# A change to a kernel

A Trainium2 kernel in Tile. Each change is traced through the code before it is run; then its result is given, and at the end why.

## The inputs

From the reference program:

~~~python
D_MODEL = 2048
BATCH = 1
SEQ = 512
DEPTH = 1
MEM_LEN = 256
DA_HEADS = 4
DA_HEAD_DIM = 128
DA_V_DIM = 2 * DA_HEAD_DIM
RET_HEADS = 4
RET_QK_DIM = 128
RET_V_DIM = 256
MIX_WIDTH = DA_HEADS * DA_V_DIM + RET_HEADS * RET_V_DIM
COL_SIZES = (
    DA_HEADS * 2 * DA_HEAD_DIM,
    DA_HEADS * 2 * DA_HEAD_DIM,
    DA_HEADS * DA_V_DIM,
    RET_HEADS * RET_QK_DIM,
    RET_HEADS * RET_QK_DIM,
    RET_HEADS * RET_V_DIM,
    RET_HEADS * RET_V_DIM,
)
IN_COLS = sum(COL_SIZES)
XATTN_HEADS = 4
XATTN_HEAD_DIM = D_MODEL // XATTN_HEADS
D_FF = ((8 * D_MODEL + 3 * 256 - 1) // (3 * 256)) * 256
BLOCK = 128
CHUNK = 128
NORM_EPS = 1e-6
NEG_INF = -1e30
kernel_name = "hybrid_diffattn_retention_block"
_drawn_inputs = setup_inputs
def setup_inputs(seed: int = 0) -> dict:
    key = jax.random.key(seed)
    ks = jax.random.split(key, 24)
    f32 = jnp.float32
    def w(k, shape, fan_in):
        return jax.random.normal(k, shape, f32) * fan_in ** -0.5
    def gain(k, shape):
        return 1.0 + 0.02 * jax.random.normal(k, shape, f32)
    return {
        "x": jax.random.normal(ks[0], (BATCH, SEQ, D_MODEL), f32),
        "mem": jax.random.normal(ks[1], (BATCH, MEM_LEN, D_MODEL), f32),
        "norm_mix_g": gain(ks[2], (DEPTH, D_MODEL)),
        "w_in": w(ks[3], (DEPTH, D_MODEL, IN_COLS), D_MODEL),
        "lambda_q1": 0.1 * jax.random.normal(ks[4], (DEPTH, DA_HEAD_DIM), f32),
        "lambda_k1": 0.1 * jax.random.normal(ks[5], (DEPTH, DA_HEAD_DIM), f32),
        "lambda_q2": 0.1 * jax.random.normal(ks[6], (DEPTH, DA_HEAD_DIM), f32),
        "lambda_k2": 0.1 * jax.random.normal(ks[7], (DEPTH, DA_HEAD_DIM), f32),
        "da_subln_g": gain(ks[8], (DEPTH, DA_V_DIM)),
        "w_o": w(ks[9], (DEPTH, MIX_WIDTH, D_MODEL), MIX_WIDTH),
        "norm_x_g": gain(ks[10], (DEPTH, D_MODEL)),
        "norm_mem_g": gain(ks[11], (DEPTH, D_MODEL)),
        "w_xq": w(ks[12], (DEPTH, D_MODEL, D_MODEL), D_MODEL),
        "w_xk": w(ks[13], (DEPTH, D_MODEL, D_MODEL), D_MODEL),
        "w_xv": w(ks[14], (DEPTH, D_MODEL, D_MODEL), D_MODEL),
        "w_xo": w(ks[15], (DEPTH, D_MODEL, D_MODEL), D_MODEL),
        "norm_ffn_g": gain(ks[16], (DEPTH, D_MODEL)),
        "w_gate": w(ks[17], (DEPTH, D_MODEL, D_FF), D_MODEL),
        "w_up": w(ks[18], (DEPTH, D_MODEL, D_FF), D_MODEL),
        "w_down": w(ks[19], (DEPTH, D_FF, D_MODEL), D_FF),
        "norm_f_g": gain(ks[20], (D_MODEL,)),
    }
def setup_inputs(seed=0):
    import zlib
    import numpy as np
    out = dict(_drawn_inputs(seed))
    spreads = {}
    factors = {'lambda_q1': 6.996,
     'da_subln_g': 5.815,
     'norm_x_g': 8.0,
     'norm_mem_g': 8.0,
     'norm_ffn_g': 4.615,
     'norm_f_g': 2.872}
    for name, (base, spread) in spreads.items():
        noise = np.random.default_rng([zlib.crc32(name.encode()), seed]).standard_normal(out[name].shape)
        drawn = base * np.exp(spread * noise) if base else spread * noise
        out[name] = __import__('jax').numpy.asarray(drawn.astype(out[name].dtype))
    for name, factor in factors.items():
        out[name] = (out[name] * factor).astype(out[name].dtype)
    return out
~~~

## The kernel

This version passes the check below.

~~~python
import math
from contextlib import ExitStack
import numpy as np
import concourse.bass as bass
import concourse.tile as tile
from concourse import mybir
from concourse.masks import make_identity
from concourse._compat import with_exitstack
F32 = mybir.dt.float32
F32R = mybir.dt.float32r
I32 = mybir.dt.int32
AF = mybir.ActivationFunctionType
ALU = mybir.AluOpType
AX = mybir.AxisListType
PSUM = bass.MemoryType.PSUM
DRAM = bass.MemoryType.DRAM
P = 128
D = 2048
KT = D // P
T = 512
NT = T // P
MEM = 256
MT = MEM // P
HEADS = 4
DFF = 5632
NB = DFF // 512
EPS = 1e-6
LAM_INIT = 0.8 - 0.6 * math.exp(-0.3 * 0)
C_DQ, C_DK, C_DV, C_RQ, C_RK, C_RV, C_RG = 0, 1024, 2048, 3072, 3584, 4096, 5120
SM = 128 ** -0.5
SX = 512 ** -0.5
LOADS_AHEAD = 5
SPLITS_AHEAD = 2
G_MIX, G_X, G_FFN, G_SUB, G_LAM = 0, 16, 32, 48, 50
NG = 54
def alibi_table():
    slopes = (2.0 ** (-8.0 * np.arange(1, HEADS + 1) / HEADS)).astype(np.float32)
    q = np.arange(P)[:, None]
    u = np.arange(T)[None, :]
    dist = q + (T - P) - u
    out = np.where(dist[None] >= 0, -slopes[:, None, None].astype(np.float64) * dist[None], -1e30)
    return (out / SM).astype(np.float32)
def decay_table():
    lg = np.log(1.0 - 2.0 ** (-5.0 - np.arange(HEADS))).astype(np.float32).astype(np.float64)
    j = np.arange(P)[:, None]
    t = np.arange(-P, T)[None, :]
    e = t - j
    out = np.where(e[None] >= 0, np.exp(lg[:, None, None] * np.maximum(e, 0)[None]), 0.0)
    return (out * SM).astype(np.float32)
@with_exitstack
def hybrid_block_kernel(ctx, tc, x, mem, norm_mix_g, w_in, lq1, lk1, lq2, lk2, subln_g, w_o, norm_x_g,
                        norm_mem_g, w_xq, w_xk, w_xv, w_xo, norm_ffn_g, w_gate, w_up, w_down, norm_f_g,
                        alibi, decay, out):
    nc = tc.nc
    x, mem, w_in, w_o = x[0], mem[0], w_in[0], w_o[0]
    w_xq, w_xk, w_xv, w_xo = w_xq[0], w_xk[0], w_xv[0], w_xo[0]
    w_gate, w_up, w_down, out = w_gate[0], w_up[0], w_down[0], out[0]
    ctx.enter_context(tc.manual_schedule())
    const = ctx.enter_context(tc.tile_pool(name="const", bufs=1))
    res = ctx.enter_context(tc.tile_pool(name="res", bufs=1))
    wp = ctx.enter_context(tc.tile_pool(name="wp", bufs=1))
    dram = ctx.enter_context(tc.tile_pool(name="dram", bufs=1, space=DRAM))
    ps_acc = ctx.enter_context(tc.tile_pool(name="ps_acc", bufs=4, space=PSUM))
    ps_aux = ctx.enter_context(tc.tile_pool(name="ps_aux", bufs=4, space=PSUM))
    def acc(name="acc"):
        return ps_acc.tile([P, 512], F32, tag="acc", name=name)
    def aux(name="aux"):
        return ps_aux.tile([P, 512], F32, tag="aux", name=name)
    phase = ExitStack()
    mp = phase.enter_context(tc.tile_pool(name="mp", bufs=1))
    ident = const.tile([P, P], F32, name="ident")
    make_identity(nc, ident)
    ones = const.tile([P, P], F32, name="ones")
    nc.vector.memset(ones, 1.0)
    gmrow = mp.tile([KT, P], F32, name="gmrow")
    nc.scalar.dma_start(out=gmrow, in_=norm_mem_g[0].rearrange("(k p) -> k p", p=P))
    grow = mp.tile([NG, P], F32, name="grow")
    for at, g in ((G_MIX, norm_mix_g), (G_X, norm_x_g), (G_FFN, norm_ffn_g)):
        nc.gpsimd.dma_start(out=grow[at:at + KT, :], in_=g[0].rearrange("(k p) -> k p", p=P))
    nc.gpsimd.dma_start(out=grow[G_SUB:G_SUB + 2, :], in_=subln_g[0].rearrange("(k p) -> k p", p=P))
    for n, v in enumerate((lq1, lk1, lq2, lk2)):
        nc.gpsimd.dma_start(out=grow[G_LAM + n:G_LAM + n + 1, :], in_=v)
    gm_ps = aux("gm_ps")
    nc.tensor.transpose(gm_ps[:, :KT], gmrow, ident[:KT, :KT])
    gm = const.tile([P, KT], F32, name="gm")
    nc.vector.tensor_copy(gm, gm_ps[:, :KT])
    gc = const.tile([P, NG], F32, name="gc")
    lam2 = const.tile([P, 2], F32, name="lam2")
    elam = const.tile([P, 2], F32, name="elam")
    lam = const.tile([P, 1], F32, name="lam")
    gsub = const.tile([P, 2], F32, name="gsub")
    def gains():
        g_ps = aux("g_ps")
        nc.tensor.transpose(g_ps[:, :NG], grow, ident[:NG, :NG])
        nc.vector.tensor_copy(gc, g_ps[:, :NG])
        for n in range(2):
            a = G_LAM + 2 * n
            nc.vector.tensor_tensor(out=lam2[:, n:n + 1], in0=gc[:, a:a + 1], in1=gc[:, a + 1:a + 2], op=ALU.mult)
        nc.vector.tensor_scalar(out=gsub, in0=gc[:, G_SUB:G_SUB + 2], scalar1=float(1.0 - LAM_INIT), scalar2=None,
                                op0=ALU.mult)
        yield
        l_ps = aux("l_ps")
        nc.tensor.matmul(l_ps[:, :2], ones, lam2, start=True, stop=True)
        nc.scalar.activation(elam, l_ps[:, :2], AF.Exp)
        nc.vector.scalar_tensor_tensor(out=lam, in0=elam[:, 0:1], scalar=float(LAM_INIT), in1=elam[:, 1:2],
                                       op0=ALU.add, op1=ALU.subtract)
    def tmp():
        return wp.tile([P, T], F32, tag="tmp", name="tmp", bufs=2)
    def split(hi, lo, src, scale=None):
        if scale is None:
            nc.scalar.copy(hi, src)
            nc.vector.tensor_tensor(out=lo, in0=src, in1=hi.bitcast(F32), op=ALU.subtract)
        else:
            nc.scalar.activation(hi, src, AF.Copy, scale=scale)
            nc.vector.scalar_tensor_tensor(out=lo, in0=src, scalar=scale, in1=hi.bitcast(F32),
                                           op0=ALU.mult, op1=ALU.subtract)
    def mm3(out_ap, lhs, rhs, first, last):
        (lh, ll), (rh, rl) = lhs, rhs
        nc.tensor.matmul(out_ap, lh, rh, start=first, stop=False)
        nc.tensor.matmul(out_ap, lh, rl, start=False, stop=False)
        nc.tensor.matmul(out_ap, ll, rh, start=False, stop=last)
    def rsqrt(dst, ss, n, pool):
        w = dst.shape[-1]
        v = pool.tile([P, w], F32, tag="rs_v", name="rs_v")
        nh = pool.tile([P, w], F32, tag="rs_h", name="rs_h")
        y = pool.tile([P, w], I32, tag="rs_y", name="rs_y")
        t = pool.tile([P, w], F32, tag="rs_t", name="rs_t")
        nc.vector.tensor_scalar(out=v, in0=ss, scalar1=1.0 / n, scalar2=EPS, op0=ALU.mult, op1=ALU.add)
        nc.vector.tensor_scalar(out=y, in0=v.bitcast(I32), scalar1=-0.5, scalar2=1597463007.0,
                                op0=ALU.mult, op1=ALU.add)
        nc.vector.tensor_scalar(out=nh, in0=v, scalar1=-0.5, scalar2=None, op0=ALU.mult)
        yf = y.bitcast(F32)
        for it in range(3):
            nc.vector.tensor_tensor(out=t, in0=yf, in1=yf, op=ALU.mult)
            nc.vector.tensor_tensor(out=t, in0=t, in1=nh, op=ALU.mult)
            nc.vector.scalar_tensor_tensor(out=dst if it == 2 else yf, in0=t, scalar=1.5, in1=yf,
                                           op0=ALU.add, op1=ALU.mult)
    def across(dst, cols, pool):
        b_ps = aux("b_ps")
        n = cols.shape[-1]
        for t in range(n):
            dg = pool.tile([P, P], F32, tag="diag", name="diag", bufs=2)
            nc.vector.tensor_scalar(out=dg, in0=ident, scalar1=cols[:, t:t + 1], scalar2=None, op0=ALU.mult)
            nc.tensor.matmul(b_ps[:, t * P:(t + 1) * P], ones, dg, start=True, stop=True)
        nc.vector.tensor_copy(dst, b_ps[:, :n * P])
    def token_sums(dst, sq):
        s_ps = aux("s_ps")
        n = dst.shape[-1]
        for t in range(n):
            nc.tensor.matmul(s_ps[:, t:t + 1], sq[:, t * P:(t + 1) * P], ones[:, 0:1], start=True, stop=True)
        nc.vector.tensor_copy(dst, s_ps[:, :n])
    plan = []
    raws, halves, side = {}, {}, []
    count = {"load": 0, "split": 0, "acc": 0}
    def load(i):
        raw = wp.tile([P, 1024], F32, tag="raw", name="raw", bufs=4)
        raws[i] = raw
        for view, src in plan[i]["src"](raw):
            nc.sync.dma_start(out=view, in_=src)
    def halve(i):
        raw = raws.pop(i)
        hi = wp.tile([P, 1024], F32R, tag="hi", name="hi", bufs=3)
        lo = wp.tile([P, 1024], F32R, tag="lo", name="lo", bufs=3)
        split(hi, lo, raw)
        halves[i] = (hi, lo)
    def step_side():
        for g in list(side):
            if next(g, "end") == "end":
                side.remove(g)
    def drain():
        while side:
            step_side()
    def load_more(upto):
        while count["load"] < min(upto, len(plan)):
            load(count["load"])
            count["load"] += 1
    def split_more(upto):
        while count["split"] < min(upto, len(plan)):
            halve(count["split"])
            count["split"] += 1
    def run_plan():
        for i, c in enumerate(plan):
            for f in c["early"]:
                f()
            load_more(i + LOADS_AHEAD)
            split_more(i + SPLITS_AHEAD)
            for f in c["before"]:
                f()
            c["use"](*halves.pop(i))
            if c["evac"] is not None:
                c["evac"]()
            step_side()
            if c["hook"] is not None:
                side.append(c["hook"]())
    def add(src, use, evac, hook):
        plan.append({"src": src, "use": use, "evac": evac, "hook": hook, "early": [], "before": []})
    def cols_chunk(w, k0, nk, *pieces):
        width = sum(n for _, n in pieces)
        def srcs(raw):
            v = raw.rearrange("p (k n) -> p k n", k=nk)
            at = 0
            for c0, n in pieces:
                yield v[:, :, at:at + n], w[k0:k0 + nk * P, c0:c0 + n].rearrange("(k p) n -> p k n", p=P)
                at += n
        assert nk * width == 1024
        return srcs
    def order(nk, nbanks, last):
        return [(a, b) for a in range(nbanks if last else nk) for b in range(nk if last else nbanks)]
    def feature_major(w, pieces, nk_total, rhs_of, n_moving, finish, hook=None, row0=0, bank=acc):
        width = sum(n for _, n in pieces)
        nk = 1024 // width
        nout = width // P
        banks = {}
        for k0 in range(0, nk_total, nk):
            last = k0 + nk >= nk_total
            def use(hi, lo, k0=k0, last=last):
                rhs = [rhs_of(k0 + kk) for kk in range(nk)]
                for a, b in order(nk, nout, last):
                    kk, o = (b, a) if last else (a, b)
                    if k0 == 0 and kk == 0:
                        banks[o] = bank(name="fm")
                    c = kk * width + o * P
                    mm3(banks[o][:, :n_moving], (hi[:, c:c + P], lo[:, c:c + P]), rhs[kk],
                        k0 + kk == 0, k0 + kk == nk_total - 1)
            add(cols_chunk(w, row0 + k0 * P, nk, *pieces), use,
                (lambda: [finish(o, banks[o]) for o in range(nout)]) if last else None, hook if last else None)
    def token_major(w, pieces, nk_total, lhs_of, ntok, finish, hook=None, row0=0):
        width = sum(n for _, n in pieces)
        nk = 1024 // width
        banks = {}
        for k0 in range(0, nk_total, nk):
            last = k0 + nk >= nk_total
            def use(hi, lo, k0=k0, last=last):
                for a, b in order(nk, ntok, last):
                    kk, t = (b, a) if last else (a, b)
                    if k0 == 0 and kk == 0:
                        banks[t] = acc(name="tm")
                    c = kk * width
                    mm3(banks[t][:, :width], lhs_of(k0 + kk, t), (hi[:, c:c + width], lo[:, c:c + width]),
                        k0 + kk == 0, k0 + kk == nk_total - 1)
            add(cols_chunk(w, row0 + k0 * P, nk, *pieces), use,
                (lambda: [finish(t, banks[t]) for t in range(ntok)]) if last else None, hook if last else None)
    xT = [res.tile([P, T], F32, name=f"xT{k}") for k in range(KT)]
    ah = [res.tile([P, T], F32R, name=f"ah{k}") for k in range(KT)]
    al = [res.tile([P, T], F32R, name=f"al{k}") for k in range(KT)]
    ssq = const.tile([P, T], F32, name="ssq")
    rx = const.tile([P, NT], F32, name="rx")
    xk_d = dram.tile([HEADS * P, 4 * MEM], F32, name="xk_d")
    h_d = dram.tile([HEADS * MEM, D], F32, name="h_d")
    def act_rhs(k):
        return ah[k], al[k]
    def act_lhs(k, t):
        return ah[k][:, t * P:(t + 1) * P], al[k][:, t * P:(t + 1) * P]
    mh = [mp.tile([P, MEM], F32R, name=f"mh{k}") for k in range(KT)]
    ml = [mp.tile([P, MEM], F32R, name=f"ml{k}") for k in range(KT)]
    ss_m = mp.tile([P, MT, 4], F32, name="ss_m")
    rm = mp.tile([P, MT], F32, name="rm")
    rm_bc = mp.tile([P, MEM], F32, name="rm_bc")
    def load_mem(g):
        for t in range(MT):
            nc.sync.dma_start(out=xT[MT * g + t], in_=mem[t * P:(t + 1) * P, g * 512:(g + 1) * 512])
    def turn_mem(k0):
        m_ps = aux("m_ps")
        for k2 in range(2):
            for t in range(MT):
                c = (k0 + k2) % 4 * P
                nc.tensor.transpose(m_ps[:, (k2 * MT + t) * P:(k2 * MT + t + 1) * P],
                                    xT[MT * (k0 // 4) + t][:, c:c + P], ident)
        for k2 in range(2):
            k = k0 + k2
            split(mh[k], ml[k], m_ps[:, k2 * MEM:(k2 + 1) * MEM], gm[:, k:k + 1])
    def start():
        load_mem(0)
        load_more(2)
        load_mem(1)
        load_more(4)
        load_mem(2)
        load_mem(3)
        turn_mem(0)
        split_more(1)
    def mem_stats():
        for g in range(4):
            for t in range(MT):
                junk = tmp()
                nc.scalar.activation(junk, xT[MT * g + t], AF.Square, accum_out=ss_m[:, t, g:g + 1])
            yield
        sm2 = mp.tile([P, MT], F32, name="sm2")
        nc.vector.tensor_reduce(out=sm2, in_=ss_m, op=ALU.add, axis=AX.X)
        rsqrt(rm, sm2, D, mp)
        yield
        across(rm_bc, rm, mp)
        yield
    def mem_rhs(k):
        return mh[k], ml[k]
    xv = {}
    def plan_memory(h):
        def fin_v(o, ps):
            if o == 0:
                xv[h] = (mp.tile([P, 4, MEM], F32R, tag="xvh", name="xvh", bufs=1),
                         mp.tile([P, 4, MEM], F32R, tag="xvl", name="xvl", bufs=1))
            split(xv[h][0][:, o, :], xv[h][1][:, o, :], ps[:, :MEM])
        def fin_k(o, ps):
            kst = mp.tile([P, MEM], F32, tag="kst", name="kst", bufs=2)
            nc.vector.tensor_tensor(out=kst, in0=ps[:, :MEM], in1=rm_bc, op=ALU.mult)
            nc.sync.dma_start(out=xk_d[h * P:(h + 1) * P, o * MEM:(o + 1) * MEM], in_=kst)
        feature_major(w_xv, [(h * 512, 512)], KT, mem_rhs, MEM, fin_v)
        feature_major(w_xk, [(h * 512, 512)], KT, mem_rhs, MEM, fin_k)
        for c0 in range(0, D, 512):
            def fin_h(t, ps, c0=c0):
                hst = mp.tile([P, 512], F32, tag="hst", name="hst", bufs=3)
                nc.scalar.activation(hst, ps, AF.Copy, scale=rm[:, t:t + 1])
                r0 = h * MEM + t * P
                nc.scalar.dma_start(out=h_d[r0:r0 + P, c0:c0 + 512], in_=hst)
            def lhs(k, t):
                return xv[h][0][:, k, t * P:(t + 1) * P], xv[h][1][:, k, t * P:(t + 1) * P]
            token_major(w_xo, [(c0, 512)], 4, lhs, MT, fin_h, row0=h * 512)
    ss_x = mp.tile([P, NT, 8], F32, name="ss_x")
    def prepare_x():
        yield from mem_stats()
        yield from gains()
        stages = {}
        def fetch(g):
            stages[g] = mp.tile([P, NT, 256], F32, tag="stage", name="x_st", bufs=2)
            nc.sync.dma_start(out=stages[g], in_=x[:, g * 256:(g + 1) * 256].rearrange("(t p) c -> p t c", p=P))
        fetch(0)
        yield
        yield
        for g in range(8):
            st = stages.pop(g)
            if g < 7:
                fetch(g + 1)
            banks = []
            for kk in range(2):
                t_ps = aux("xt_ps")
                for t in range(NT):
                    nc.tensor.transpose(t_ps[:, t * P:(t + 1) * P], st[:, t, kk * P:(kk + 1) * P], ident)
                banks.append(t_ps)
                yield
                nc.vector.tensor_copy(xT[g * 2 + kk], banks[kk])
            for t in range(NT):
                junk = tmp()
                nc.scalar.activation(junk[:, :256], st[:, t, :], AF.Square, accum_out=ss_x[:, t, g:g + 1])
                if t % 2:
                    yield
        sx4 = mp.tile([P, NT], F32, name="sx4")
        nc.vector.tensor_reduce(out=sx4, in_=ss_x, op=ALU.add, axis=AX.X)
        rsqrt(rx, sx4, D, mp)
        yield
        r_bc = mp.tile([P, T], F32, name="r_bc")
        across(r_bc, rx, mp)
        yield
        for k in range(KT):
            xn = tmp()
            nc.vector.tensor_tensor(out=xn, in0=xT[k], in1=r_bc, op=ALU.mult)
            yield
            split(ah[k], al[k], xn, gc[:, G_MIX + k:G_MIX + k + 1])
            yield
    live = {}
    pool = {}
    def half_pair(tag, shape, bufs=1):
        return (pool[0].tile(shape, F32R, tag=tag + "h", name=tag + "h", bufs=bufs),
                pool[0].tile(shape, F32R, tag=tag + "l", name=tag + "l", bufs=bufs))
    def sub(pair, *idx):
        return pair[0][idx], pair[1][idx]
    def plan_values(h):
        def fin_v(t, ps):
            if t == 0:
                live["v", h] = half_pair("v", [P, NT, 256])
            split(*sub(live["v", h], slice(None), t), ps[:, :256])
        def fin_vg(t, ps):
            fin_v(t, ps)
            if t == 0:
                live["g", h] = pool[0].tile([P, NT, 256], F32, tag="gate", name="gate", bufs=1)
            nc.scalar.activation(live["g", h][:, t, :], ps[:, 256:], AF.Silu)
        if h < 4:
            token_major(w_in, [(C_DV + h * 256, 256)], KT, act_lhs, NT, fin_v)
        else:
            r = h - 4
            token_major(w_in, [(C_RV + r * 256, 256), (C_RG + r * 256, 256)], KT, act_lhs, NT, fin_vg)
    def plan_qk(h):
        def fin_diff(o, ps):
            if o == 0:
                live["qk", h] = half_pair("qk", [P, 4, T])
            split(*sub(live["qk", h], slice(None), o), ps)
        if h < 4:
            feature_major(w_in, [(C_DQ + h * 256, 256), (C_DK + h * 256, 256)], KT, act_rhs, T, fin_diff,
                          hook=lambda: diff_head(h))
        else:
            r = h - 4
            feature_major(w_in, [(C_RQ + r * P, P), (C_RK + r * P, P)], KT, act_rhs, T, fin_diff,
                          hook=lambda: ret_head(h))
    def head_norm(om, ss):
        rs = pool[0].tile([P, NT], F32, tag="rs", name="rs", bufs=1)
        rsqrt(rs, ss, 256, pool[0])
        return rs
    def to_mixed(h, om, scale):
        mx = half_pair("mx", [P, 2, T])
        live["mx", h] = mx
        banks = []
        for e in range(2):
            t_ps = aux("mx_ps")
            for t in range(NT):
                nc.tensor.transpose(t_ps[:, t * P:(t + 1) * P], om[:, t, e * P:(e + 1) * P], ident)
            banks.append(t_ps)
        yield
        for e in range(2):
            split(mx[0][:, e, :], mx[1][:, e, :], banks[e], scale(e))
    def diff_head(h):
        qk = live["qk", h]
        tab = pool[0].tile([P, 640], F32, tag="tab", name="tab", bufs=1)
        nc.sync.dma_start(out=tab[:, :T], in_=alibi[h])
        om = pool[0].tile([P, NT, 256], F32, tag="om", name="om", bufs=1)
        ss = pool[0].tile([P, NT], F32, tag="ss", name="ss", bufs=1)
        stage = {}
        def scores(i):
            nk = max(256, (i + 1) * P)
            banks = []
            for c in range(2):
                s_ps = aux("s_ps")
                mm3(s_ps[:, :nk], sub(qk, slice(None), c, slice(i * P, (i + 1) * P)),
                    sub(qk, slice(None), 2 + c, slice(0, nk)), True, True)
                banks.append(s_ps)
            stage["s", i] = banks
        def exps(i):
            n = (i + 1) * P
            e = pool[0].tile([P, 2, (P, 2 * P, T, T)[i]], F32, tag=("e3", "e1", "gate", "e3")[i], name="e", bufs=1)
            st = pool[0].tile([P, 8], F32, tag="st", name="st", bufs=4)
            for c in range(2):
                nc.vector.tensor_tensor_reduce(out=e[:, c, :n], in0=stage["s", i][c][:, :n], in1=tab[:, T - n:T],
                                               op0=ALU.add, op1=ALU.max, scale=SM, scalar=-3e38,
                                               accum_out=st[:, c:c + 1])
            nc.vector.tensor_scalar(out=st[:, 2:4], in0=st[:, 0:2], scalar1=-1.0, scalar2=None, op0=ALU.mult)
            for c in range(2):
                nc.scalar.activation(e[:, c, :n], e[:, c, :n], AF.Exp, bias=st[:, 2 + c:3 + c],
                                     accum_out=st[:, 4 + c:5 + c])
            stage["e", i] = (e, st)
        def combine(i):
            n = (i + 1) * P
            e, st = stage["e", i]
            nc.vector.reciprocal(st[:, 6:8], st[:, 4:6])
            nc.vector.tensor_scalar(out=e[:, 1, :n], in0=e[:, 1, :n], scalar1=st[:, 7:8], scalar2=lam,
                                    op0=ALU.mult, op1=ALU.mult)
            nc.vector.scalar_tensor_tensor(out=e[:, 0, :n], in0=e[:, 0, :n], scalar=st[:, 6:7],
                                           in1=e[:, 1, :n], op0=ALU.mult, op1=ALU.subtract)
        def turn(i):
            e, _ = stage.pop(("e", i))
            t_ps = aux("at_ps")
            for j in range(i + 1):
                nc.tensor.transpose(t_ps[:, j * P:(j + 1) * P], e[:, 0, j * P:(j + 1) * P], ident)
            stage["t", i] = t_ps
        def halve_weights(i):
            n = (i + 1) * P
            stage["a", i] = half_pair("at" if i % 2 else "at0", [P, n])
            split(*stage["a", i], stage.pop(("t", i))[:, :n])
        def values(i):
            v, at = live["v", h], stage.pop(("a", i))
            o_ps = aux("o_ps")
            for j in range(i + 1):
                mm3(o_ps[:, :256], sub(at, slice(None), slice(j * P, (j + 1) * P)), sub(v, slice(None), j),
                    j == 0, j == i)
            stage["o", i] = o_ps
        def collect(i):
            o_ps = stage.pop(("o", i))
            nc.vector.tensor_copy(om[:, i, :], o_ps[:, :256])
            junk = tmp()[:, :256]
            nc.scalar.activation(junk, o_ps[:, :256], AF.Square, accum_out=ss[:, i:i + 1])
        steps = ((0, scores), (3, turn), (5, values), (1, exps), (2, combine), (4, halve_weights), (6, collect))
        for n in range(NT + 6):
            for late, f in steps:
                if 0 <= n - late < NT:
                    f(n - late)
            yield
        rs = head_norm(om, ss)
        for t in range(NT):
            nc.vector.tensor_scalar(out=om[:, t, :], in0=om[:, t, :], scalar1=rs[:, t:t + 1], scalar2=None,
                                    op0=ALU.mult)
        yield
        yield from to_mixed(h, om, lambda e: gsub[:, e:e + 1])
    def ret_head(h):
        qk = live["qk", h]
        tab = pool[0].tile([P, 640], F32, tag="tab", name="tab", bufs=1)
        nc.sync.dma_start(out=tab, in_=decay[h - 4])
        om = pool[0].tile([P, NT, 256], F32, tag="om", name="om", bufs=1)
        ss = pool[0].tile([P, NT], F32, tag="ss", name="ss", bufs=1)
        rts, all_banks, outs = [], [], []
        for p in range(2):
            nj = 2 * p + 2
            i0 = p * 256
            banks = []
            for j in range(nj):
                if j % 2 == 0:
                    banks.append(aux("rs_ps"))
                mm3(banks[-1][:, (j % 2) * 256:(j % 2 + 1) * 256], sub(qk, slice(None), 1, slice(j * P, (j + 1) * P)),
                    sub(qk, slice(None), 0, slice(i0, i0 + 256)), True, True)
            all_banks.append(banks)
        yield
        for p in range(2):
            nj = 2 * p + 2
            i0 = p * 256
            st = pool[0].tile([P, nj, 256], F32, tag=("e1", "e3")[p], name="rst", bufs=1)
            rt = half_pair("at" if p else "at0", [P, nj, 256])
            for j in range(nj):
                a = i0 - j * P + P
                nc.vector.tensor_tensor(out=st[:, j, :], in0=all_banks[p][j // 2][:, (j % 2) * 256:(j % 2 + 1) * 256],
                                        in1=tab[:, a:a + 256], op=ALU.mult)
            yield
            split(rt[0], rt[1], st)
            rts.append(rt)
            yield
        while ("g", h) not in live:
            yield
        yield
        v = live["v", h]
        for p in range(2):
            o_ps = aux("ro_ps")
            for ii in range(2):
                i = 2 * p + ii
                for j in range(i + 1):
                    mm3(o_ps[:, ii * 256:(ii + 1) * 256], sub(rts[p], slice(None), j, slice(ii * P, (ii + 1) * P)),
                        sub(v, slice(None), j), j == 0, j == i)
            outs.append(o_ps)
        yield
        for p in range(2):
            nc.vector.tensor_copy(om[:, 2 * p:2 * p + 2, :], outs[p].rearrange("p (i c) -> p i c", i=2))
            for ii in range(2):
                junk = tmp()[:, :256]
                nc.scalar.activation(junk, outs[p][:, ii * 256:(ii + 1) * 256], AF.Square,
                                     accum_out=ss[:, 2 * p + ii:2 * p + ii + 1])
        rs = head_norm(om, ss)
        gate = live["g", h]
        for t in range(NT):
            nc.vector.scalar_tensor_tensor(out=om[:, t, :], in0=om[:, t, :], scalar=rs[:, t:t + 1],
                                           in1=gate[:, t, :], op0=ALU.mult, op1=ALU.mult)
        yield
        yield from to_mixed(h, om, lambda e: None)
    def plan_wo(h, done=None):
        for c0 in range(0, D, 512):
            def fin(o, ps, c0=c0):
                k = c0 // P + o
                nc.vector.tensor_tensor(out=xT[k], in0=xT[k], in1=ps, op=ALU.add)
                if done is not None:
                    done(k)
            feature_major(w_o, [(c0, 512)], 2, lambda k: sub(live["mx", h], slice(None), k), T, fin, row0=h * 256)
    prep = {"done": KT, "ready": 0, "gen": None}
    def prepare(at):
        prep.update(done=0, ready=0)
        for k in range(KT):
            while prep["ready"] <= k:
                yield
            split(ah[k], al[k], xT[k], gc[:, at + k:at + k + 1])
            prep["done"] = k + 1
            square(k)
            if k % 2:
                yield
        yield
        st4 = wp.tile([P, NT], F32, tag="st4", name="st4", bufs=1)
        token_sums(st4, ssq)
        yield
        rsqrt(rx, st4, D, wp)
    def square(k):
        if k == 0:
            nc.scalar.activation(ssq, xT[k], AF.Square)
        else:
            sq = tmp()
            nc.scalar.activation(sq, xT[k], AF.Square)
            nc.vector.tensor_tensor(out=ssq, in0=ssq, in1=sq, op=ALU.add)
    def start_prepare(at):
        prep["gen"] = prepare(at)
        side.append(prep["gen"])
        next(prep["gen"])
    def prepared_rhs(k):
        while prep["done"] <= k:
            next(prep["gen"])
        return ah[k], al[k]
    marks = []
    def plan_xq(h):
        def fin(o, ps):
            if o == 0:
                live["xq"] = half_pair("xq", [P, 4, T])
            split(*sub(live["xq"], slice(None), o), ps)
        def fetch():
            live["raw"] = pool[0].tile([P, 4, MEM], F32, tag="xe", name="xkr", bufs=1)
            nc.sync.dma_start(out=live["raw"].rearrange("p o m -> p (o m)"), in_=xk_d[h * P:(h + 1) * P, :])
        def halve_keys():
            live["xk"] = half_pair("xk", [P, 4, MEM])
            split(*live["xk"], live["raw"])
        feature_major(w_xq, [(h * 512, 512)], KT, prepared_rhs, T, fin, hook=lambda: cross_head(h))
        marks.append((len(plan) - 3, fetch))
        marks.append((len(plan) - 1, halve_keys))
    def cross_head(h):
        xk = live["xk"]
        xq = live["xq"]
        banks = []
        for i in range(NT):
            if i % 2 == 0:
                banks.append(aux("xs_ps"))
            for d in range(4):
                mm3(banks[-1][:, (i % 2) * MEM:(i % 2 + 1) * MEM], sub(xq, slice(None), d, slice(i * P, (i + 1) * P)),
                    sub(xk, slice(None), d), d == 0, d == 3)
        yield
        sc = pool[0].tile([P, 5, NT], F32, tag="xst", name="xst", bufs=1)
        nc.vector.tensor_scalar(out=sc[:, 0, :], in0=rx, scalar1=float(SX), scalar2=None, op0=ALU.mult)
        e = pool[0].tile([P, NT, MEM], F32, tag="xe", name="xe", bufs=1)
        for b in range(2):
            nc.vector.tensor_reduce(out=sc[:, 1, 2 * b:2 * b + 2], in_=banks[b].rearrange("p (i m) -> p i m", i=2),
                                    op=ALU.max, axis=AX.X)
        nc.vector.scalar_tensor_tensor(out=sc[:, 2, :], in0=sc[:, 1, :], scalar=-1.0, in1=sc[:, 0, :],
                                       op0=ALU.mult, op1=ALU.mult)
        for i in range(NT):
            nc.scalar.activation(e[:, i, :], banks[i // 2][:, (i % 2) * MEM:(i % 2 + 1) * MEM], AF.Exp,
                                 scale=sc[:, 0, i:i + 1], bias=sc[:, 2, i:i + 1], accum_out=sc[:, 3, i:i + 1])
        yield
        nc.vector.reciprocal(sc[:, 4, :], sc[:, 3, :])
        for i in range(NT):
            nc.vector.tensor_scalar(out=e[:, i, :], in0=e[:, i, :], scalar1=sc[:, 4, i:i + 1], scalar2=None,
                                    op0=ALU.mult)
        banks = []
        for m in range(MT):
            t_ps = aux("xt_ps")
            for i in range(NT):
                nc.tensor.transpose(t_ps[:, i * P:(i + 1) * P], e[:, i, m * P:(m + 1) * P], ident)
            banks.append(t_ps)
        yield
        pt = live["pt"]
        for m in range(MT):
            split(*sub(pt, slice(None), h * MT + m), banks[m])
        live["pt_done"] = h
    def pt_rhs(k):
        while live["pt_done"] < k // MT:
            step_side()
        return sub(live["pt"], slice(None), k)
    def plan_xo():
        for c0 in range(0, D, 512):
            def fin(o, ps, c0=c0):
                k = c0 // P + o
                nc.vector.tensor_tensor(out=xT[k], in0=xT[k], in1=ps, op=ALU.add)
                prep["ready"] = k + 1
            feature_major(h_d, [(c0, 512)], HEADS * MT, pt_rhs, T, fin)
    turns = [0]
    def alternate():
        turns[0] += 1
        return (acc, aux)[turns[0] % 2 == 0]
    def plan_gate(b):
        def fin(o, ps):
            t = tmp()
            nc.vector.tensor_tensor(out=t, in0=ps, in1=live["r_bc"], op=ALU.mult)
            s = pool[0].tile([P, T], F32, tag=f"gs{o}", name="gs", bufs=1)
            nc.scalar.activation(s, t, AF.Silu)
            nc.vector.tensor_tensor(out=s, in0=s, in1=live["r_bc"], op=ALU.mult)
            live["s", o] = s
        feature_major(w_gate, [(b * 512, 512)], KT, prepared_rhs, T, fin, bank=alternate())
    def plan_up(b):
        def fin(o, ps):
            if o == 0:
                live["a"] = half_pair("a", [P, 4, T])
            s = live["s", o]
            nc.vector.tensor_tensor(out=s, in0=ps, in1=s, op=ALU.mult)
            split(*sub(live["a"], slice(None), o), s)
        feature_major(w_up, [(b * 512, 512)], KT, prepared_rhs, T, fin, bank=alternate())
    def plan_down(b):
        for c0 in range(0, D, 512):
            def fin(o, ps, c0=c0):
                k = c0 // P + o
                nc.vector.tensor_tensor(out=xT[k], in0=xT[k], in1=ps, op=ALU.add)
                prep["ready"] = k + 1
            feature_major(w_down, [(c0, 512)], 4, lambda k: sub(live["a"], slice(None), k), T, fin, row0=b * 512,
                          bank=alternate())
    def last_weights():
        raw = {}
        def fetch(j):
            raw[j] = wp.tile([P, 1024], F32, tag="raw", name="raw", bufs=4)
            r0, c0 = (NB - 1) * 512 + j % 2 * 256, j // 2 * 512
            nc.sync.dma_start(out=raw[j].rearrange("p (k n) -> p k n", k=2),
                              in_=w_down[r0:r0 + 256, c0:c0 + 512].rearrange("(k p) n -> p k n", p=P))
        fetch(0)
        fetch(1)
        yield
        for j in range(KT // 2):
            for kk in range(2):
                split(ah[2 * j + kk], al[2 * j + kk], raw[j][:, kk * 512:(kk + 1) * 512])
            if j + 2 < KT // 2:
                fetch(j + 2)
            yield
    def turn_residual():
        live["y"] = [pool[0].tile([P, D], F32, name=f"y{t}") for t in range(NT)]
        for k0 in range(0, KT, 4):
            for t in range(NT):
                t_ps = acc("y_ps")
                for k in range(4):
                    nc.tensor.transpose(t_ps[:, k * P:(k + 1) * P], xT[k0 + k][:, t * P:(t + 1) * P], ident)
                nc.vector.tensor_copy(live["y"][t][:, k0 * P:k0 * P + 512], t_ps)
                if t % 2:
                    yield
        for c in range(4):
            nc.gpsimd.dma_start(out=xT[c], in_=norm_f_g[c * 512:(c + 1) * 512].partition_broadcast(P))
    def finish():
        a = live["a"]
        for t in range(NT):
            y = live["y"][t]
            ss = wp.tile([P, 4], F32, tag="yss", name="yss", bufs=2)
            banks = [(aux if t % 2 else acc)("y") for c in range(4)]
            for u, v in order(4, 4, t > 0):
                k, c = (v, u) if t else (u, v)
                w = 4 * c + k
                mm3(banks[c], (a[0][:, k, t * P:(t + 1) * P], a[1][:, k, t * P:(t + 1) * P]), (ah[w], al[w]),
                    k == 0, k == 3)
            for c in range(4):
                yc = y[:, c * 512:(c + 1) * 512]
                nc.vector.tensor_tensor(out=yc, in0=yc, in1=banks[c], op=ALU.add)
                sq = tmp()
                nc.scalar.activation(sq, yc, AF.Square, accum_out=ss[:, c:c + 1])
                nc.vector.tensor_tensor(out=yc, in0=yc, in1=xT[c], op=ALU.mult)
            s1 = wp.tile([P, 1], F32, tag="ys1", name="ys1", bufs=2)
            nc.vector.tensor_reduce(out=s1, in_=ss, op=ALU.add, axis=AX.X)
            rsqrt(rx[:, t:t + 1], s1, D, wp)
            for c in range(4):
                yc = y[:, c * 512:(c + 1) * 512]
                if c % 2:
                    nc.scalar.activation(yc, yc, AF.Copy, scale=rx[:, t:t + 1])
                else:
                    nc.vector.tensor_scalar(out=yc, in0=yc, scalar1=rx[:, t:t + 1], scalar2=None, op0=ALU.mult)
                nc.sync.dma_start(out=out[t * P:(t + 1) * P, c * 512:(c + 1) * 512], in_=yc)
    def new_phase(name):
        def begin():
            phase.close()
            pool[0] = phase.enter_context(tc.tile_pool(name=name, bufs=1))
        return begin
    def before(f):
        marks.append((len(plan), f))
    for h in range(HEADS):
        plan_memory(h)
    before(drain)
    before(new_phase("mix"))
    for h in range(8):
        plan_qk(h)
        plan_values(h)
        if h >= 1:
            plan_wo(h - 1)
    before(drain)
    before(lambda: start_prepare(G_X))
    plan_wo(7, lambda k: prep.update(ready=k + 1))
    before(new_phase("cross"))
    def begin_cross():
        live["pt"] = half_pair("pt", [P, HEADS * MT, T])
        live["pt_done"] = -1
    before(begin_cross)
    for h in range(HEADS):
        plan_xq(h)
    before(lambda: start_prepare(G_FFN))
    plan_xo()
    def begin_ffn():
        live["r_bc"] = pool[0].tile([P, T], F32, name="r_bc")
    def spread():
        while prep["gen"] in side:
            step_side()
        across(live["r_bc"], rx, wp)
    before(new_phase("ffn"))
    before(begin_ffn)
    plan_gate(0)
    marks.append((len(plan) - 1, spread))
    plan_up(0)
    for b in range(1, NB):
        plan_gate(b)
        plan_down(b - 1)
        plan_up(b)
    marks.append((len(plan) - 9, lambda: side.append(last_weights())))
    marks.append((len(plan) - 8, lambda: side.append(turn_residual())))
    for i, f in marks:
        plan[i]["before"].append(f)
    for n in range(1, KT // 2):
        plan[n - 1]["early"].append(lambda n=n: turn_mem(2 * n))
    plan[KT // 2]["early"].append(lambda: side.append(prepare_x()))
    start()
    run_plan()
    drain()
    finish()
    phase.close()
_INS = ['x', 'mem', 'norm_mix_g', 'w_in', 'lambda_q1', 'lambda_k1', 'lambda_q2', 'lambda_k2', 'da_subln_g', 'w_o',
        'norm_x_g', 'norm_mem_g', 'w_xq', 'w_xk', 'w_xv', 'w_xo', 'norm_ffn_g', 'w_gate', 'w_up', 'w_down',
        'norm_f_g']
_OUTS = [((1, T, D), 'float32')]
def kernel(**inputs):
    import concourse.bacc as _bacc
    from concourse.bass_utils import run_bass_kernel_spmd as _run
    nc = _bacc.Bacc("TRN2", target_bir_lowering=False, num_devices=1)
    arrays, args = {}, []
    given = {name: np.ascontiguousarray(inputs[name]) for name in _INS}
    given["alibi"] = alibi_table()
    given["decay"] = decay_table()
    for name, a in given.items():
        arrays[f"in_{name}_dram"] = a
        args.append(nc.dram_tensor(f"in_{name}_dram", a.shape, mybir.dt.from_np(a.dtype), kind="ExternalInput").ap())
    for i, (shape, dtype) in enumerate(_OUTS):
        dt = mybir.dt.from_np(np.dtype(dtype))
        args.append(nc.dram_tensor(f"out_{i}_dram", shape, dt, kind="ExternalOutput").ap())
    with tile.TileContext(nc) as tc:
        hybrid_block_kernel(tc, *args)
    r = _run(nc, [arrays], core_ids=[0])
    got = tuple(r.results[0][f"out_{i}_dram"] for i in range(len(_OUTS)))
    return got[0]
~~~

## The check

Each version is built for the chip and then run in the instruction-level simulator with its race detector on. The run must end, and the outputs must be finite and agree with the reference within bounds. A version can fail by a data race, a semaphore race, a deadlock, NaN or inf, wrong values, a read of memory that it has not written, or a refusal by the build. The simulator fills memory that was never written with NaN and refuses most reads of bytes that still belong to an earlier tile. Tile gives a tile its slot at its first write; tiles of one tag take their slots in the order in which the code first writes them, while other ready work may be reordered; a deadlock over slots is found when the kernel is built.

## Change 1, to the kernel above

~~~diff
--- before.py
+++ after.py
@@ -29,8 +29,8 @@
 C_DQ, C_DK, C_DV, C_RQ, C_RK, C_RV, C_RG = 0, 1024, 2048, 3072, 3584, 4096, 5120
 SM = 128 ** -0.5
 SX = 512 ** -0.5
-LOADS_AHEAD = 5
-SPLITS_AHEAD = 2
+LOADS_AHEAD = 6
+SPLITS_AHEAD = 3
 G_MIX, G_X, G_FFN, G_SUB, G_LAM = 0, 16, 32, 48, 50
 NG = 54
 def alibi_table():
@@ -135,13 +135,17 @@
             nc.vector.tensor_tensor(out=t, in0=t, in1=nh, op=ALU.mult)
             nc.vector.scalar_tensor_tensor(out=dst if it == 2 else yf, in0=t, scalar=1.5, in1=yf,
                                            op0=ALU.add, op1=ALU.mult)
-    def across(dst, cols, pool):
+    def across(dst, cols):
+        n = cols.shape[-1]
+        dg = tmp()
+        for t in range(n):
+            nc.vector.tensor_scalar(out=dg[:, t * P:(t + 1) * P], in0=ident, scalar1=cols[:, t:t + 1], scalar2=None,
+                                    op0=ALU.mult)
+        yield
         b_ps = aux("b_ps")
-        n = cols.shape[-1]
         for t in range(n):
-            dg = pool.tile([P, P], F32, tag="diag", name="diag", bufs=2)
-            nc.vector.tensor_scalar(out=dg, in0=ident, scalar1=cols[:, t:t + 1], scalar2=None, op0=ALU.mult)
-            nc.tensor.matmul(b_ps[:, t * P:(t + 1) * P], ones, dg, start=True, stop=True)
+            nc.tensor.matmul(b_ps[:, t * P:(t + 1) * P], ones, dg[:, t * P:(t + 1) * P], start=True, stop=True)
+        yield
         nc.vector.tensor_copy(dst, b_ps[:, :n * P])
     def token_sums(dst, sq):
         s_ps = aux("s_ps")
@@ -189,11 +193,12 @@
             c["use"](*halves.pop(i))
             if c["evac"] is not None:
                 c["evac"]()
-            step_side()
+            if c["side"]:
+                step_side()
             if c["hook"] is not None:
                 side.append(c["hook"]())
     def add(src, use, evac, hook):
-        plan.append({"src": src, "use": use, "evac": evac, "hook": hook, "early": [], "before": []})
+        plan.append({"src": src, "use": use, "evac": evac, "hook": hook, "early": [], "before": [], "side": True})
     def cols_chunk(w, k0, nk, *pieces):
         width = sum(n for _, n in pieces)
         def srcs(raw):
@@ -288,7 +293,7 @@
         nc.vector.tensor_reduce(out=sm2, in_=ss_m, op=ALU.add, axis=AX.X)
         rsqrt(rm, sm2, D, mp)
         yield
-        across(rm_bc, rm, mp)
+        yield from across(rm_bc, rm)
         yield
     def mem_rhs(k):
         return mh[k], ml[k]
@@ -300,7 +305,7 @@
                          mp.tile([P, 4, MEM], F32R, tag="xvl", name="xvl", bufs=1))
             split(xv[h][0][:, o, :], xv[h][1][:, o, :], ps[:, :MEM])
         def fin_k(o, ps):
-            kst = mp.tile([P, MEM], F32, tag="kst", name="kst", bufs=2)
+            kst = mp.tile([P, MEM], F32, tag="kst", name="kst", bufs=4)
             nc.vector.tensor_tensor(out=kst, in0=ps[:, :MEM], in1=rm_bc, op=ALU.mult)
             nc.sync.dma_start(out=xk_d[h * P:(h + 1) * P, o * MEM:(o + 1) * MEM], in_=kst)
         feature_major(w_xv, [(h * 512, 512)], KT, mem_rhs, MEM, fin_v)
@@ -347,7 +352,7 @@
         rsqrt(rx, sx4, D, mp)
         yield
         r_bc = mp.tile([P, T], F32, name="r_bc")
-        across(r_bc, rx, mp)
+        yield from across(r_bc, rx)
         yield
         for k in range(KT):
             xn = tmp()
@@ -461,7 +466,7 @@
             stage["o", i] = o_ps
         def collect(i):
             o_ps = stage.pop(("o", i))
-            nc.vector.tensor_copy(om[:, i, :], o_ps[:, :256])
+            nc.scalar.copy(om[:, i, :], o_ps[:, :256])
             junk = tmp()[:, :256]
             nc.scalar.activation(junk, o_ps[:, :256], AF.Square, accum_out=ss[:, i:i + 1])
         steps = ((0, scores), (3, turn), (5, values), (1, exps), (2, combine), (4, halve_weights), (6, collect))
@@ -521,7 +526,7 @@
             outs.append(o_ps)
         yield
         for p in range(2):
-            nc.vector.tensor_copy(om[:, 2 * p:2 * p + 2, :], outs[p].rearrange("p (i c) -> p i c", i=2))
+            nc.scalar.copy(om[:, 2 * p:2 * p + 2, :], outs[p].rearrange("p (i c) -> p i c", i=2))
             for ii in range(2):
                 junk = tmp()[:, :256]
                 nc.scalar.activation(junk, outs[p][:, ii * 256:(ii + 1) * 256], AF.Square,
@@ -684,13 +689,15 @@
     def turn_residual():
         live["y"] = [pool[0].tile([P, D], F32, name=f"y{t}") for t in range(NT)]
         for k0 in range(0, KT, 4):
+            banks = []
             for t in range(NT):
                 t_ps = acc("y_ps")
                 for k in range(4):
                     nc.tensor.transpose(t_ps[:, k * P:(k + 1) * P], xT[k0 + k][:, t * P:(t + 1) * P], ident)
-                nc.vector.tensor_copy(live["y"][t][:, k0 * P:k0 * P + 512], t_ps)
-                if t % 2:
-                    yield
+                banks.append(t_ps)
+            yield
+            for t in range(NT):
+                nc.vector.tensor_copy(live["y"][t][:, k0 * P:k0 * P + 512], banks[t])
         for c in range(4):
             nc.gpsimd.dma_start(out=xT[c], in_=norm_f_g[c * 512:(c + 1) * 512].partition_broadcast(P))
     def finish():
@@ -704,22 +711,23 @@
                 w = 4 * c + k
                 mm3(banks[c], (a[0][:, k, t * P:(t + 1) * P], a[1][:, k, t * P:(t + 1) * P]), (ah[w], al[w]),
                     k == 0, k == 3)
+            gained = [xT[4 + (4 * t + c) % 12] for c in range(4)]
             for c in range(4):
                 yc = y[:, c * 512:(c + 1) * 512]
                 nc.vector.tensor_tensor(out=yc, in0=yc, in1=banks[c], op=ALU.add)
                 sq = tmp()
                 nc.scalar.activation(sq, yc, AF.Square, accum_out=ss[:, c:c + 1])
-                nc.vector.tensor_tensor(out=yc, in0=yc, in1=xT[c], op=ALU.mult)
+                nc.vector.tensor_tensor(out=gained[c], in0=yc, in1=xT[c], op=ALU.mult)
             s1 = wp.tile([P, 1], F32, tag="ys1", name="ys1", bufs=2)
             nc.vector.tensor_reduce(out=s1, in_=ss, op=ALU.add, axis=AX.X)
             rsqrt(rx[:, t:t + 1], s1, D, wp)
             for c in range(4):
-                yc = y[:, c * 512:(c + 1) * 512]
                 if c % 2:
-                    nc.scalar.activation(yc, yc, AF.Copy, scale=rx[:, t:t + 1])
+                    nc.scalar.activation(gained[c], gained[c], AF.Copy, scale=rx[:, t:t + 1])
                 else:
-                    nc.vector.tensor_scalar(out=yc, in0=yc, scalar1=rx[:, t:t + 1], scalar2=None, op0=ALU.mult)
-                nc.sync.dma_start(out=out[t * P:(t + 1) * P, c * 512:(c + 1) * 512], in_=yc)
+                    nc.vector.tensor_scalar(out=gained[c], in0=gained[c], scalar1=rx[:, t:t + 1], scalar2=None,
+                                            op0=ALU.mult)
+                nc.sync.dma_start(out=out[t * P:(t + 1) * P, c * 512:(c + 1) * 512], in_=gained[c])
     def new_phase(name):
         def begin():
             phase.close()
@@ -736,6 +744,9 @@
         plan_values(h)
         if h >= 1:
             plan_wo(h - 1)
+            if h < 7:
+                for c in plan[-4:]:
+                    c["side"] = False
     before(drain)
     before(lambda: start_prepare(G_X))
     plan_wo(7, lambda k: prep.update(ready=k + 1))
@@ -753,18 +764,18 @@
     def spread():
         while prep["gen"] in side:
             step_side()
-        across(live["r_bc"], rx, wp)
+        side.append(across(live["r_bc"], rx))
     before(new_phase("ffn"))
     before(begin_ffn)
     plan_gate(0)
-    marks.append((len(plan) - 1, spread))
+    marks.append((len(plan) - 3, spread))
     plan_up(0)
     for b in range(1, NB):
         plan_gate(b)
         plan_down(b - 1)
         plan_up(b)
     marks.append((len(plan) - 9, lambda: side.append(last_weights())))
-    marks.append((len(plan) - 8, lambda: side.append(turn_residual())))
+    marks.append((len(plan) - 8, lambda: side.insert(0, turn_residual())))
     for i, f in marks:
         plan[i]["before"].append(f)
     for n in range(1, KT // 2):
~~~

### Trace

**Step 1. The hunks.**
- `LOADS_AHEAD` 5→6, `SPLITS_AHEAD` 2→3: tags `raw` (4 slots), `hi` and `lo` (3 slots each).
- `across` becomes a generator: one `tmp` for all diagonals, then a yield, then matmuls into `b_ps`, then a yield, then the copy to `dst`.
- `run_plan` and `add`: `step_side()` is now conditional on `c["side"]`.
- `mem_stats` and `prepare_x`: `yield from across(...)` for `rm_bc` and `r_bc`.
- `kst` goes from 2 to 4 buffers.
- `collect` and `ret_head`: the copies out of PSUM move to ScalarE.
- `turn_residual`: four `acc` banks are filled, then a yield, then four copies.
- `finish`: the result goes to `gained[c] = xT[4 + (4t+c) % 12]`.
- The `plan_wo` chunks planned at h = 1..6 do not step the side list.
- `spread` appends `across` to `side`, and its mark moves from `len(plan) - 1` to `len(plan) - 3`.
- `turn_residual` is inserted at the front of `side`.

**Step 2. Lookahead.** At trip i, `load_more(i+6)` writes raw i+5. The previous trip split up to i+1, so raws i+2..i+5 are live: 4 in 4 slots. `split_more(i+3)` makes halves i+2 while i and i+1 are live: 3 in 3 slots. At trip 0, `start` has loaded 0..3 and split 0. Loads 4 and 5 then need the slots of raws 0 and 1. Raw 1 is split just after load 5 is written, by halves whose inputs are already queued, and `sync` has nothing that this split needs behind load 5. In the printed code that wait has a way out, because the split runs on ScalarE and VectorE, whose queues may run ahead of it.

**Step 3. `across` for `rm_bc`: is it written before its first read?** The generator takes more steps now, so its steps are counted against the chunks. `plan_memory(0)` starts with `w_xv`: width 512, nk = 2, KT = 16, so 8 chunks, 0..7. `w_xk` takes chunks 8..15. `prepare_x` is appended by `plan[KT // 2]["early"]`, that is at chunk 8. `run_plan` orders each trip as `use`, `evac`, `step_side`. The steps are:
- ends of 8, 9, 10, 11: squares for g = 0..3, each followed by `yield`;
- end of 12: `sm2`, `rsqrt(rm, ...)`, `yield`;
- end of 13: diagonals into `dg`, first yield of `across`;
- end of 14: matmuls into `b_ps`, second yield;
- end of 15: `nc.vector.tensor_copy(dst, b_ps[:, :n * P])` writes `rm_bc`.

Chunk 15 is the last of `w_xk` for h = 0, so its evac runs `fin_k` for o = 0..3: `nc.vector.tensor_tensor(out=kst, in0=ps[:, :MEM], in1=rm_bc, op=ALU.mult)`. The evac comes before `step_side()` in the same trip. The read of `rm_bc` is therefore traced before its only write. Before the change the copy was made inside the step at the end of chunk 13.

**Step 4. Can something else step the generator earlier?** `step_side` is called from `run_plan`, `drain`, `pt_rhs` and `spread`. The first `drain` mark stands after all four `plan_memory` calls, and the other two belong to later phases. `turn_mem` in `early` steps nothing. The `side` flags of chunks 8..15 are True, which adds no extra step. So nothing writes `rm_bc` before chunk 15's evac. Dependencies follow the order in which accesses are traced, so the later copy cannot feed the earlier reads; it becomes a write after them. The tile has no contents, and not even a slot, at that read.

**Step 5. `spread` and the FFN `r_bc`.** `plan_gate(0)` has 8 chunks, and `len(plan) - 3` is its chunk 5. `spread` exhausts the prepare generator and then appends `across`. End of chunk 5: diagonals. End of chunk 6: matmuls. Chunk 7: `evac` runs `fin` with `in1=live["r_bc"]`, and only after it does `step_side` copy into `r_bc`. The same one-step shortfall occurs again, for a second tile. It is met much later than the first.

**Step 6. `r_bc` in `prepare_x`.** Here `yield from across(r_bc, rx)` finishes before the loop `for k in range(KT)` of the same generator reads it. The order is inherent, so this one is sound.

**Step 7. Skipped side steps in the mix phase.** A differential head needs 13 steps: 10 in the loop, 1 norm, then transposes, then splits. It gets 4 (its values) + 8 (next qk) + at least 4 (next values) = 16 before its `plan_wo` reads `live["mx", h]`. Its `values(0)` is in step 6, while `live["v", h]` exists from the evac before step 4. A retention head sees its gate at step 8 and ends at step 12 or so. The budget holds.

**Step 8. ScalarE copies.** `nc.scalar.copy(om..., o_ps...)` reads fp32 PSUM and writes fp32 SBUF. The Trainium skill's PSUM page allows ScalarE to read PSUM. The 3-D view of `ret_head` keeps [P, 2, 256] on both sides.

**Step 9. `turn_residual`.** `alternate()` hands out `acc` on odd calls and `aux` on even ones. Gate and up take calls 1 and 2, and each later b takes 6, so every up has an even call: `plan_up(10)` sits in `aux`. The four `acc` banks of a k0 are free, since `plan_down(9)` evacuated at chunk L-9. The copies come before the next four allocations. Five steps fit in the 8 chunks of up, and all `xT` are complete at L-8.

**Step 10. End-of-plan raws.** `last_weights` still overwrites `ah[2j]` after up chunk j used it, because it is stepped after `use`. At L-9 three raws are live (L-6..L-4) before `fetch(0)` and `fetch(1)`. The slot for `fetch(1)` is freed by the split of L-6 in the next trip, which needs only halves slots released by use of L-9. No cycle appears.

**Step 11. `gained`.** t = 0 uses xT[4..7], t = 1 uses 8..11, t = 2 uses 12..15, and t = 3 returns to 4..7 behind the output DMAs of t = 0, a tracked write after read. The gains in xT[0..3] are never overwritten. This closes.

**Step 12. Weighing.** Two tiles are read one side step before their only write: `rm_bc` at chunk 15 and the FFN `r_bc` at the end of `plan_gate(0)`. Both hold on every schedule, since the tracing order itself is wrong. The first met is `rm_bc` in `fin_k` for h = 0. The expected failure is a read of memory never written, reported either when the tile is read without a slot or as unwritten bytes in simulation. NaN would be only the consequence.

Verdict before the run: it reads memory that it has not written, or goes out of bounds (chance of passing: 3 in 100).

### Result

The version read memory that it had not written, or went out of bounds.

~~~text
RuntimeError: Attempt to read data for sbuf tensor rm_bc_190 (id: 100) accessed memory that's uninitialized
~~~

## Trying a fix

Step 3 found this fault: `rm_bc_190` in the message is its `rm_bc`, read by `fin_k` at chunk 15 before that chunk's side step writes it. Step 5 has the same slip for `live["r_bc"]`. Both generators must start one chunk sooner, which keeps both yields of `across`.

~~~diff
--- before.py
+++ after.py
@@ -769,5 +769,5 @@
     before(begin_ffn)
     plan_gate(0)
-    marks.append((len(plan) - 3, spread))
+    marks.append((len(plan) - 4, spread))
     plan_up(0)
     for b in range(1, NB):
@@ -781,5 +781,5 @@
     for n in range(1, KT // 2):
         plan[n - 1]["early"].append(lambda n=n: turn_mem(2 * n))
-    plan[KT // 2]["early"].append(lambda: side.append(prepare_x()))
+    plan[KT // 2 - 1]["early"].append(lambda: side.append(prepare_x()))
     start()
     run_plan()
~~~

The copy into `rm_bc` now falls at the end of chunk 14, and the FFN copy at the end of chunk 6, each before the evac of its group's last chunk. The last `turn_mem` runs at chunk 6, so squares from chunk 7 meet no unfinished turn. The prepare generator ends with gate chunk 3, just before `spread`. No tile grows. The remaining risk is a later fault that the first one hid. Chance of passing: 88 in 100.

The patched version passed the check.

The run confirms that both result copies now precede their readers in the checked order; the patched version was not run on a chip. The patch cures the order and adds no wait that the reads do not need. It keeps both yields of `across` and leaves each copy one trip before its reader. Dropping the second yield would mend both places too, at the price of part of the change. No run tested the `spread` edit alone.

## Why change 1 failed

The rule comes from the code: `run_plan` calls `c["evac"]()` before `step_side()`, so what the side step at the end of a trip writes can serve only later chunks. Before the change `across` ran whole: for `rm_bc` inside the side step at the end of chunk 13, two trips before the first reader, and for the FFN `r_bc` inside `spread`, a mark that ran before the evac of the same trip. By the code a chip would be harmed too: the copy is issued after the reads, so `kst` would be scaled by leftover bytes and stored to `xk_d`.

The trace in hindsight. The verdict before the run was right, and step 3 decided it; its count from chunk 8 to chunk 15 recounts correctly.

Step 7 is false for head 3 where it says "8 (next qk) + at least 4 (next values)". The next head is a retention head, with 4 qk chunks and 8 value chunks. The total of 16 stands.

The second fault of step 5 was never run, because the simulator stopped at the first. By the code it is real, and the patched version does not have it, since the mark moved to `len(plan) - 4`. The pass of that version covers the lookahead, the skipped side steps, `turn_residual` and `gained` for the simulator only.

To carry over. When a helper called whole becomes a generator stepped once per chunk, count the steps from where it joins the side list to the write of its result, and compare with the first reader, knowing that an evac runs before its own chunk's side step.
